# A change to a kernel

A Trainium2 kernel in Tile. Each change is traced through the code before it is run; then its result is given, and at the end why.

## The inputs

From the reference program:

~~~python
D_MODEL = 1024
BATCH = 1
SEQ = 512
DEPTH = 2
GRID_W = 64
CTX_LEN = 256
HEAD_DIM = 64
MIX_W = D_MODEL
Q_BLOCK = 128
ROPE_THETA = 10000.0
DIFF_HEADS = MIX_W // 2 // (2 * HEAD_DIM)
DIFF_QK = DIFF_HEADS * 2 * HEAD_DIM
DIFF_V = DIFF_HEADS * 2 * HEAD_DIM
GQA_HEADS = MIX_W // 2 // HEAD_DIM
GQA_KV_HEADS = max(1, GQA_HEADS // 4)
GQA_GROUP = GQA_HEADS // GQA_KV_HEADS
GQA_Q = GQA_HEADS * HEAD_DIM
GQA_KV_W = GQA_KV_HEADS * HEAD_DIM
AB_Q = DIFF_QK + GQA_Q
AB_KV = DIFF_QK + DIFF_V + 2 * GQA_KV_W
AB_OUT = DIFF_V + GQA_Q
WINDOW = 128
WIN_HEADS = MIX_W // 2 // HEAD_DIM
WIN_KV_HEADS = max(1, WIN_HEADS // 4)
WIN_GROUP = WIN_HEADS // WIN_KV_HEADS
WIN_Q = WIN_HEADS * HEAD_DIM
WIN_KV_W = WIN_KV_HEADS * HEAD_DIM
NA_HEADS = MIX_W // 2 // HEAD_DIM
NA_W = NA_HEADS * HEAD_DIM
NA_ROWS_MAX = 8
NA_COLS = 16
CD_Q = WIN_Q + NA_W
CD_KV = 2 * WIN_KV_W + 2 * NA_W
CD_OUT = WIN_Q + NA_W
N_GROUPS = 4
EXPERTS_PER_GROUP = 8
TOP_K_IN_GROUP = 2
MOE_BLOCK = 128
def setup_inputs(seed=0):
    out = dict(first_inputs(seed))
    for name, value in second_inputs(seed + 1).items():
        if name != "x":
            out[name + "_2"] = value
    return out
def setup_inputs(seed=0):
    import zlib
    import numpy as np
    out = dict(_drawn_inputs(seed))
    spreads = {}
    factors = {'mod_b': 3.254,
     'diff_lambda': 5.607,
     'diff_subln_g': 8.0,
     'gqa_qk_g': 24.886,
     'win_sink': 59.336,
     'na_rpb': 64.0,
     'moe_b_group': 28.322,
     'moe_b_router': 21.578,
     'b_alpha_2': 2.874,
     'gla_norm_g_2': 6.053,
     'b_gate_2': 8.0,
     'post_mix_g_2': 3.43,
     'pre_ffn_g_2': 3.343,
     'post_ffn_g_2': 50.572,
     'ff_conv_b_2': 4.932}
    for name, (base, spread) in spreads.items():
        noise = np.random.default_rng([zlib.crc32(name.encode()), seed]).standard_normal(out[name].shape)
        drawn = base * np.exp(spread * noise) if base else spread * noise
        out[name] = jnp.asarray(drawn.astype(out[name].dtype))
    for name, factor in factors.items():
        out[name] = (out[name] * factor).astype(out[name].dtype)
    return out
~~~

## The kernel

This version passes the check below. Parts that the changes do not touch are left out, as marked.

~~~python
import math
from contextlib import ExitStack
from itertools import chain
import numpy as np
import concourse.bass as bass
import concourse.tile as tile
from concourse import mybir
from concourse.bass import ds
from concourse.masks import make_identity
from concourse._compat import with_exitstack
F32 = mybir.dt.float32
FR = mybir.dt.float32r
BF = mybir.dt.bfloat16
I32 = mybir.dt.int32
AF = mybir.ActivationFunctionType
OP = mybir.AluOpType
# ... lines 17 to 19 left out
P = 128
D = 1024
KC = D // P
NLAT, NCTX = 512, 256
# ... lines 24 to 26 left out
LAM_INIT = 0.8 - 0.6 * math.exp(-0.3 * 0)
class Stream:
# ... lines 29 to 35 stand in the diff
        i = (len(self.raw) - self.skip) % n if n else 0
        new = [pool.tile([P, self.size], F32, name=f"raw{n + j}", bufs=1) for j in range(raws)]
        self.slots, self.skip = new + self.slots[i:] + self.slots[:i], len(self.raw)
# ... lines 39 to 51 stand in the diff
            self.raw.append(t)
# ... lines 53 to 79 stand in the diff
        y = front(i + 1) if i + 1 < n else None
        yield
        back(i, x)
        x = y
class Parts:
    def __init__(self, pool, other):
        self.pool, self.other = pool, other
    def tile(self, shape, dtype, tag, name, **kw):
        pool, tag = self.other.get(tag, (self.pool, tag))
        return pool.tile(shape, dtype, tag=tag, name=name, **kw)
class Kern:
    def __init__(self, ctx, tc, A, dbg):
        self.ctx, self.tc, self.nc, self.A, self.dbg = ctx, tc, tc.nc, A, dbg
    def run(self):
# ... lines 94 to 103 left out
        for layer, nb in ((0, 6), (1, 4)):
            with tc.tile_pool(name=f"a{layer}", bufs=1) as atp:
# ... lines 106 to 110 left out
                ring = xs.enter_context(tc.tile_pool(name=f"ex{layer}", bufs=1, side="right"))
                rt = self.route_tables(ring)
                st = Stream(self, ring, self.expert_plan(layer, rt), 4, 3)
# ... lines 114 to 117 left out
            with tc.tile_pool(name=f"er{layer}", bufs=1) as more:
# ... lines 119 to 125 left out
    def mm3(self, out, lh, ll, rh, rl, start, stop):
        nc = self.nc
# ... lines 128 to 136 stand in the diff
        t = pool.tile([P, n], F32, tag="rs_t", name="rs_t")[:parts]
        m = pool.tile([P, n], F32, tag="rs_m", name="rs_m")[:parts]
        i = pool.tile([P, n], I32, tag="rs_i", name="rs_i")[:parts]
        nc.vector.tensor_scalar(i, v.bitcast(I32), 1, None, op0=OP.logical_shift_right)
        nc.vector.tensor_scalar(y.bitcast(I32), i, -1.0, float(0x5F3759DF), op0=OP.mult, op1=OP.add)
        nc.vector.tensor_scalar_mul(m, v, -0.5)
        for _ in range(3):
# ... lines 144 to 150 left out
    def consts(self):
        nc, tc, ctx, A = self.nc, self.tc, self.ctx, self.A
        cp = ctx.enter_context(tc.tile_pool(name="cp", bufs=1))
# ... lines 154 to 156 left out
    def first_consts(self):
        nc, tc, A = self.nc, self.tc, self.A
        self.cp = cp = self.res_stack.enter_context(tc.tile_pool(name="c1", bufs=1, side="right"))
        self.tri = cp.tile([P, P], BF, name="tri")
        with tc.tile_pool(name="c1t", bufs=1) as tp:
# ... lines 162 to 166 left out
        self.iota_r = cp.tile([P, P], F32, name="iota_r")
        nc.gpsimd.iota(self.iota_r, pattern=[[1, P]], base=0, channel_multiplier=0, allow_small_or_imprecise_dtypes=True)
# ... lines 169 to 173 left out
        self.small = self.res_stack.enter_context(tc.tile_pool(name="small", bufs=2, side="right"))
        self.mcol = cp.tile([P, 2, 2, KC, 2], F32, name="mcol")
    def silu_c(self, ps, pool):
        nc, A, cp = self.nc, self.A, self.cp
# ... lines 178 to 182 left out
        pt = ps.tile([P, 512], F32, tag="aux", name="pt")
        self.transpose(pt[:, :16], sr)
        self.c2 = cp.tile([P, KC, 2, 2], FR, name="c2")
        c2 = pt[:, :16].rearrange("p (w k) -> p k w", w=2)
# ... lines 187 to 201 stand in the diff
            yield
        return pm
    def first_mods(self, st, pool, ps):
        nc, A = self.nc, self.A
        pc = ps.tile([P, KC, 8], F32, tag="aux", name="pc")
        for j in (1, 0):
            row = pool.tile([5, D], F32, tag="row", name="row")
            nc.gpsimd.dma_start(row[4:5], A["mod_b"][0:1, j * D:(j + 1) * D])
            pm = yield from self.mod_products(st, ps)
            for n in range(2):
                nc.scalar.activation(row[:4, n * 512:(n + 1) * 512], pm[n], AF.Copy)
            for k in range(KC):
                self.transpose(pc[:, k, :5], row[:, k * P:(k + 1) * P])
            t = pool.tile([P, KC, 5], F32, tag="cols", name="cols")
            nc.scalar.activation(t, pc[:, :, :5], AF.Copy)
# ... lines 217 to 223 stand in the diff
        def fetch(out, ap):
# ... lines 225 to 231 stand in the diff
                g, b = small("mg"), small("mbb")
# ... lines 233 to 248 stand in the diff
                nc.vector.tensor_scalar_mul(t, t, 1.0 / ALPHA)
# ... lines 250 to 260 left out
                    pc = ps.tile([P, 2, 2, KC], F32, tag="aux", name="pc")
# ... lines 262 to 264 left out
    def normed(self, pool, x, out, eps):
        nc = self.nc
        st = pool.tile([P, 2, 6], F32, tag="ln_st", name="ln_st")
# ... lines 268 to 281 left out
            t = ps.tile([P, 4, P], F32, tag="aux", name="pt")
# ... lines 283 to 312 left out
            t = ps.tile([P, 3, P], F32, tag="aux", name="t")
# ... lines 314 to 317 left out
    def project(self, st, W, b, aT, pm, c0=0):
        for k in range(KC):
            if len(W) <= k // 2:
                W.append(st.get(ahead=st.bufs - 4))
            h, l = W[k // 2]
            tok = slice(b * P, (b + 1) * P)
# ... lines 324 to 330 stand in the diff
    def put_k(self, dh, dl, c):
        self.nc.scalar.activation(dh, c, AF.Copy)
        self.nc.vector.tensor_sub(dl, c, dh)
    def rope_to(self, dst, t, src, cs):
        nc = self.nc
        c, s = cs[:, 0], cs[:, 1]
# ... lines 337 to 340 left out
    def mixer_ab(self, atp):
        nc, tc, A, cp = self.nc, self.tc, self.A, self.cp
        NT, NB = NLAT + NCTX, 6
        with ExitStack() as es:
# ... lines 345 to 348 left out
            mp = ent(tc.tile_pool(name="m0m", bufs=1))
            tbl = ent(tc.tile_pool(name="m0t", bufs=1))
            qp = ent(tc.tile_pool(name="m0q", bufs=2))
            xl = op_.tile([P, 6, NT], F32, tag="oT", name="xl").rearrange("p a t -> p (a t)")
            xc = qp.tile([P, 6, NT], F32, tag="QK", name="xc").rearrange("p a t -> p (a t)")
            x = [(xl if b < 4 else xc)[:, b % 4 * D:(b % 4 + 1) * D] for b in range(NB)]
            xs = ExitStack()
# ... lines 356 to 369 stand in the diff
                    nc.sync.dma_start(x[b], A["x"][0, b * P:(b + 1) * P] if b < 4 else A["ctx"][0, (b - 4) * P:(b - 3) * P])
            xs.close()
            wp = ent(tc.tile_pool(name="m0w", bufs=1))
            st = Stream(self, wp, plan, 4, 6, 768)
            nlam = cp.tile([P, 1], F32, name="nlam")
            with tc.tile_pool(name="m0l", bufs=1) as lp:
# ... lines 376 to 396 left out
                rt = tbl.tile([P, 4, 2, 2, 64], F32, tag="rt", name="rt")
# ... lines 398 to 414 left out
                        t = ps.tile([P, 3, P], F32, tag="aux", name="t")
# ... lines 416 to 422 left out
            def project(u):
# ... lines 424 to 430 left out
                Q = QK[:, 0:nq]
# ... lines 432 to 440 left out
                    pm = ps.tile([P, 512], F32, tag="mm", name="pm")
# ... lines 442 to 498 left out
                    po = ps.tile([P, 512], F32, tag="aux", name="po")
# ... lines 500 to 511 left out
                        t = ps.tile([P, 3, P], F32, tag="aux", name="t")
# ... lines 513 to 525 left out
            def attend_gqa(u):
# ... lines 527 to 536 left out
                def back(i, p):
# ... lines 538 to 540 left out
                    po = ps.tile([P, 512], F32, tag="aux", name="po")
# ... lines 542 to 544 left out
                    rows, ch, tok = slice(o0, o0 + 64), 4 + (u - 4) * 2 + h // 2, slice(b * P, (b + 1) * P)
# ... lines 546 to 552 left out
                for i in range(4 * NB):
# ... lines 554 to 557 left out
                    if u == 5 and i % 4 == 0:
                        self.split(o[0][:, i // 4], o[1][:, i // 4], oT[:, i // 4])
            o = []
            first = project(0)
            for b in range(NB):
# ... lines 563 to 580 stand in the diff
        NT, NB = NLAT + NCTX, 6
        W = 80
        with ExitStack() as es:
            ent = es.enter_context
            op_ = ent(tc.tile_pool(name="m1o", bufs=1))
# ... lines 586 to 601 stand in the diff
            qp = ent(tc.tile_pool(name="m1q", bufs=2))
            t = op_.tile([P, 7 * NLAT], F32, tag="oT", name="t_o")
            ys, at = [t[:, i * D:(i + 1) * D] for i in range(2)], [t[:, i * 512:(i + 1) * 512] for i in (4, 5, 6)]
            t = qp.tile([P, 3584], F32, tag="QK", name="t_qk")
            gate, gain = [t[:, i * D:(i + 1) * D] for i in range(2)], t[:, 2 * D:3 * D]
            bias = qp.tile([P, D], F32, tag="VW", name="bias", bufs=1)
# ... lines 608 to 621 left out
            zero = ap.tile([P, 512], F32, tag="rp", name="zero", bufs=1)[:8]
# ... lines 623 to 633 left out
                        t = ps.tile([P, 3, P], F32, tag="aux", name="t")
# ... lines 635 to 657 left out
                    t = ps.tile([P, 3, P], F32, tag="aux", name="t")
# ... lines 659 to 661 left out
                po = ps.tile([P, 512], F32, tag="aux", name="po")
# ... lines 663 to 678 left out
                    pm = ps.tile([P, 512], F32, tag="mm", name="pm")
# ... lines 680 to 697 left out
            def attend_window(g):
                Q, K, V = ready[g]
                def front(i):
                    b, h = divmod(i, 4)
                    l0, l1 = max(0, b - 1), min(4, b + 2)
                    s0 = 512 - (l1 - l0) * P
                    q = Q[:, h, b * P:(b + 1) * P]
                    s = ps.tile([P, 768], F32, tag="s", name="s")
                    for w in range(2):
                        nc.tensor.matmul(s[:, s0:512], q, K[:, w, l0 * P:l1 * P], start=w == 0, stop=w == 1)
                    for w in range(2):
                        nc.tensor.matmul(s[:, 512:768], q, K[:, w, NLAT:NT], start=w == 0, stop=w == 1)
                    if b > 0:
                        nc.vector.tensor_add(s[:, s0:s0 + P], s[:, s0:s0 + P], wmask[:, 0])
                    if b < 3:
                        nc.vector.tensor_add(s[:, 512 - P:512], s[:, 512 - P:512], wmask[:, 1])
                    return softmax(s, s0, 768, 4 * g + h)
                def back(i, p):
                    b, h = divmod(i, 4)
                    o0 = (h % 2) * 64
                    po = values(p, [V[:, j] for j in [*range(max(0, b - 1), min(4, b + 2)), 4, 5]], o0)
                    nc.scalar.activation(oT[o0:o0 + 64, g * 2 + h // 2, b * P:(b + 1) * P], po, AF.Copy)
                yield from piped(16, front, back)
# ... lines 721 to 725 left out
                KX = qp.tile([P, 2, 2, NCTX], FR, tag="KX", name="KX")
                VX = qp.tile([P, 2, P], F32, tag="V", name="VX")
                VW = qp.tile([P, 4, 2, P], F32, tag="VW", name="VW", bufs=1)
                rp = ap.tile([P, 2, 256], F32, tag="rp", name="rp", bufs=1)
# ... lines 730 to 746 left out
                    pm = ps.tile([P, 512], F32, tag="mm", name="pm")
# ... lines 748 to 770 left out
            def attend_near(u):
                Q, K, KX, VX, VW, rp = ready[2 + u]
                nc.sync.dma_start(rp, A["na_rpb"][:, 2 * u:2 * u + 2])
                bms = {}
                def front(i):
                    g, h = divmod(i, 2)
                    if h == 0:
                        bms[g] = ap.tile([P, 2, 256], F32, tag="bm", name="bm", bufs=1)
                        nc.gpsimd.tensor_add(bms[g], rp, nmask[:, g:g + 1].to_broadcast([P, 2, 256]))
                    q = Q[:, h, g].rearrange("p r i -> p (r i)")
                    s = ps.tile([P, 768], F32, tag="s", name="s")
                    for w in range(2):
                        nc.tensor.matmul(s[:, 0:256], q, K[:, h, w, :, 16 * g:16 * g + 32], start=w == 0, stop=w == 1)
                    for w in range(2):
                        nc.tensor.matmul(s[:, 256:512], q, KX[:, h, w], start=w == 0, stop=w == 1)
                    nc.vector.tensor_add(s[:, 0:256], s[:, 0:256], bms[g][:, h])
                    return softmax(s, 0, 512, None)
                def back(i, p):
                    g, h = divmod(i, 2)
                    hs = slice(h * 64, (h + 1) * 64)
                    po = values(p, [VW[:, g, 0, hs], VW[:, g, 1, hs], VX[:, 0, hs], VX[:, 1, hs]], h * 64)
                    to = lambda t: t[hs, 4 + u, :NLAT].rearrange("p (r g i) -> p g r i", g=4, i=16)[:, g]
                    po = po.rearrange("p (r i) -> p r i", i=16)
                    if u < 3:
                        nc.scalar.activation(to(oT), po, AF.Copy)
                    else:
                        self.split(to(o[0]), to(o[1]), po)
                        if i < 7:
                            self.split(o[0][:, i, :NLAT], o[1][:, i, :NLAT], oT[:, i])
# ... lines 800 to 806 stand in the diff
                n = self.res[:, b]
                self.modulate(n, b, 1, aT, at, ps)
                if b < 4:
# ... lines 810 to 844 stand in the diff
        with ExitStack() as es:
# ... lines 846 to 863 left out
            with tc.tile_pool(name="txl", bufs=2) as lp:
# ... lines 865 to 877 left out
                def back(b, f):
                    fs = [lp.tile([P, KC, P], FR, tag="f" + x, name="f" + x, bufs=1) for x in "hl"]
                    for k0 in (0, 4):
                        t = ps.tile([P, 4, P], F32, tag="aux", name="t")
# ... lines 882 to 884 left out
                    pl = ps.tile([P, 512], F32, tag="aux", name="pl")
# ... lines 886 to 891 left out
                for n in range(2):
                    W = [st.get(), st.get()]
# ... lines 894 to 923 left out
    def tables(self, nb, lg, F, rt, rp, ps):
# ... lines 925 to 970 left out
        both = rp.tile([P, nb, 32], BF, name="both")
# ... lines 972 to 975 left out
        pp = ps.tile([P, 512], F32, tag="aux", name="pp")
# ... lines 977 to 981 left out
        pc = ps.tile([P, 512], F32, tag="aux", name="pc")
# ... lines 983 to 1007 left out
        nc.vector.tensor_copy(rt["reg"][:, 0], base[0:1])
        nc.vector.tensor_copy(rt["reg"][:, 1], pc[0:1, :32])
        rank = rt["rank"]
        for k in range(2):
            nc.vector.tensor_mul(t, oh[:, k], ppv)
            red(rank[:, k, :nb], t, OP.add)
        bt = rp.tile([P, 2, nb, 32], F32, name="bt")
        for k, w in enumerate((w1, w2)):
            nc.vector.tensor_mul(bt[:, k], oh[:, k], bc(w, 32))
# ... lines 1017 to 1027 stand in the diff
        tile_ = lambda name, *sh: rp.tile(list(sh), F32, name=name)
        t = tile_("okt", P, nb, 32)
        for k in range(2):
            nc.vector.tensor_mul(t, oh[:, k], self.iota_r[:, None, 0:32].to_broadcast([P, nb, 32]))
            e = tile_(f"oke{k}", P, nb)
            nc.vector.tensor_reduce(e, t, axis=AX.X, op=OP.add)
            nc.vector.scalar_tensor_tensor(rt["key"][:, k, :nb], e, 1024.0, rt["rank"][:, k, :nb], op0=OP.mult, op1=OP.add)
            nc.vector.tensor_copy(rt["val"][:, k, :nb, 0], self.tok1[:, :nb])
            nc.vector.tensor_scalar_add(rt["val"][:, k, :nb, 1], pos[:, k], 1.0)
            nc.vector.tensor_copy(rt["val"][:, k, :nb, 2], ws[k])
        p = ps.tile([P, 512], F32, tag="aux", name="po")
# ... lines 1039 to 1044 left out
        n = tile_("on", 32, 1)
# ... lines 1046 to 1048 left out
        p = ps.tile([P, 512], F32, tag="aux", name="po")
        nc.tensor.matmul(p[:32, 0:1], self.tri[:32, :32], nbf, start=True, stop=True)
        first = tile_("ofirst", 32, 1)
        nc.vector.tensor_copy(first, p[:32, 0:1])
        last = tile_("olast", 32, 1)
# ... lines 1054 to 1062 left out
        p = ps.tile([P, 512], F32, tag="aux", name="po")
        pv = p[:, :3 * (nj + 1)].rearrange("p (a j) -> p a j", a=3)
        nc.tensor.matmul(p[:, :3 * (nj + 1)], self.ones_b[:32], r.rearrange("p a j -> p (a j)"), start=True, stop=True)
        nc.vector.tensor_scalar(rt["je"][0:1, :nj], pv[0:1, 0, :nj], 31.0, None, op0=OP.min)
        nc.vector.tensor_copy(rt["je"][0:1, 15:16], pv[0:1, 2, 0:1])
        t = tile_("oj", P, nj)
        nc.vector.tensor_sub(t, self.iota_r[:, 0:nj], pv[:, 1, :nj])
        nc.vector.tensor_scalar(t, t, 1.0, 128.0, op0=OP.add, op1=OP.mult)
# ... lines 1071 to 1088 stand in the diff
        nc, tc, A = self.nc, self.tc, self.A
        nt = nb * P
        with ExitStack() as es:
            ent = es.enter_context
            ps = ent(tc.tile_pool(name="exps", bufs=2, space=PSUM))
            xg1 = ent(tc.tile_pool(name="exg", bufs=1))
            xp = ent(tc.tile_pool(name="exx", bufs=2))
            xg = [xg1.tile([P, D], F32, name=f"xg{i}") for i in range(3)]
# ... lines 1097 to 1104 left out
            def rows(e, move):
                with tc.issue_after(st.last):
                    start, n = (nc.values_load(rt["reg"][0:1, i, e:e + 1], engines=[mybir.EngineType.SP],
                                               min_val=0, max_val=2 * nt) for i in range(2))
                    done = []
# ... lines 1110 to 1120 left out
            def gather(x, gi):
                nc.gpsimd.indirect_dma_start(out=x, out_offset=None, in_=self.f_d[:nt],
                                             in_offset=bass.IndirectOffsetOnAxis(ap=gi, axis=0),
                                             bounds_check=nt - 1, oob_is_err=False)
            def turn(x):
                xs = [xp.tile([P, KC, P], FR, tag="x" + v, name="x" + v) for v in "hl"]
                for i in (0, 4):
                    t = ps.tile([P, 4, P], F32, tag="t", name="t")
                    for j in range(4):
                        self.transpose(t[:, j], x[:, (i + j) * P:(i + j + 1) * P])
                    self.split(xs[0][:, i:i + 4], xs[1][:, i:i + 4], t)
                return xs
            def up(xs, W):
                pms = []
                for i in range(2):
                    pm = ps.tile([P, 512], F32, tag=f"u{i}", name="pm")
                    for k in range(KC):
                        if k % 4 == 0:
                            w = W()
                        self.mm3(pm, xs[0][:, k], xs[1][:, k], w[0][:, k % 4], w[1][:, k % 4], k == 0, k == KC - 1)
                    pms.append(pm)
                sg = xp.tile([P, 512], F32, tag="sg", name="sg")
                nc.scalar.activation(sg, pms[0], AF.Silu)
                nc.vector.tensor_mul(sg, sg, pms[1])
                return sg
            def turn_up(sg):
                t = ps.tile([P, 4, P], F32, tag="t", name="t")
                for j in range(4):
                    self.transpose(t[:, j], sg[:, j * P:(j + 1) * P])
                gs = [xp.tile([P, 4, P], FR, tag="g" + v, name="g" + v) for v in "hl"]
                self.split(*gs, t)
                return gs
            def down(gs, W, sw):
                ys = xp.tile([P, D], F32, tag="ys", name="ys")
                pms = [ps.tile([P, 512], F32, tag="y", name="py") for _ in range(2)]
                for k in range(4):
                    if k % 2 == 0:
                        w = W()
                    for n in range(2):
                        c = slice(n * 512, (n + 1) * 512)
                        self.mm3(pms[n], gs[0][:, k], gs[1][:, k], w[0][:, k % 2, c], w[1][:, k % 2, c], k == 0, k == 3)
                for n in range(2):
                    c = slice(n * 512, (n + 1) * 512)
                    nc.scalar.activation(ys[:, c], pms[n], AF.Copy, scale=sw)
                    if layer == 1:
                        nc.gpsimd.tensor_mul(ys[:, c], ys[:, c], gate[:, c])
                return ys
            for e in range(2):
                fetch(e)
            E = mybir.EngineType
            get = lambda: st.get(ahead=2)
            with tc.manual_schedule(engines={E.PE, E.Activation, E.DVE}):
                xs, gs = turn(xg[0]), None
                for e in range(33):
# ... lines 1175 to 1180 stand in the diff
                    if gs:
                        ys = down(gs, get, rt["sw"][:, e - 1:e])
                    if e < 32:
                        gs_ = turn_up(sg)
# ... lines 1185 to 1187 left out
                    if e in range(4, 4 + 2 * nb, 2):
                        r = self.res[:, e // 2 - 2]
                        nc.gpsimd.tensor_mul(r, r, gb[:, 0])
# ... lines 1191 to 1224 stand in the diff
                        extra(js[-1] + 1)
            extra(0)
    def products(self, layer, out, b, k, add):
        kw = {"compute_op": OP.add} if add else {}
        self.nc.gpsimd.indirect_dma_start(out=out, out_offset=None, in_=self.y_d[:2 * (NLAT if layer else NLAT + NCTX)],
                                          in_offset=bass.IndirectOffsetOnAxis(ap=self.pos[:, k, b:b + 1], axis=0), **kw)
    def combine(self, layer, b, y=None, gate=None):
# ... lines 1232 to 1252 left out
    def turned(self, n, b, hT, pt):
        for k0 in (0, 4):
# ... lines 1255 to 1258 left out
            self.split(hT[0][:, k0:k0 + 4, tok], hT[1][:, k0:k0 + 4, tok], t)
    def second(self):
        nc, tc, A = self.nc, self.tc, self.A
        w_in = A["w_in_2"][0]
        plan = []
# ... lines 1264 to 1273 stand in the diff
            for c in (1552, 2064, 2576):
                cols(w_in, c + c0, 256)
        for h in range(4):
            if h % 2 == 0:
# ... lines 1278 to 1284 stand in the diff
                cols(A["w_branch_2"][0, g], d * 256, 256)
        rows(A["w_mix_out_2"][0], 2)
        for c in range(0, 22 * P, 256):
            cols(A["w_ff_gate_2"][0], c, 256)
            cols(A["w_ff_up_2"][0], c, 256)
        rows(A["w_ff_down_2"][0], 2)
        with tc.tile_pool(name="sbw", bufs=1) as wp:
# ... lines 1292 to 1294 left out
        pm = self.ps.tile([P, 512], F32, tag="mm", name="pm")
# ... lines 1296 to 1298 left out
    def proj(self, w, tok, pm, c=0):
# ... lines 1300 to 1302 left out
    def second_body(self):
        nc, tc, A = self.nc, self.tc, self.A
        ws, proj_T = self.ws, self.proj_T
        with ExitStack() as es:
# ... lines 1307 to 1311 left out
            self.hTl = hTl = hp.tile([P, KC, 512], FR, tag="hl", name="hTl")
            with tc.tile_pool(name="sbx", bufs=2) as xp:
# ... lines 1314 to 1329 left out
                    self.turned(n, b, (hTh, hTl), lambda: ps.tile([P, 4, P], F32, tag="aux", name="pt"))
# ... lines 1331 to 1337 left out
                return tuple(pool.tile([P, 4, 512], FR, name=f"y{x}") for x in "hl")
# ... lines 1339 to 1347 left out
            if "s_yT" in self.dbg:
                with tc.tile_pool(name="sbd", bufs=1) as dp:
# ... lines 1350 to 1371 left out
                            pb = ps.tile([P, 512], F32, tag="mm", name="pb")
# ... lines 1373 to 1430 left out
    def out_rows(self, lhs, kc, gname, dst, xp, then=None):
        nc, tc, A = self.nc, self.tc, self.A
# ... lines 1433 to 1468 left out
        nc, A = self.nc, self.A
# ... lines 1470 to 1504 left out
                pm = ps.tile([P, 512], F32, tag="mm", name="pm")
# ... lines 1506 to 1509 left out
        nc, tc, A = self.nc, self.tc, self.A
# ... lines 1511 to 1541 left out
                pa = ps.tile([P, 2, 256], F32, tag="aux", name="pa")
# ... lines 1543 to 1565 left out
                        pe = ps.tile([P, 3, P], F32, tag="aux", name="pe")
# ... lines 1567 to 1578 left out
                        Pl = g2.tile([P, 512], F32, tag="P", name="Pl")
# ... lines 1580 to 1588 left out
                        pg = ps.tile([P, 512], F32, tag="aux", name="pg")
# ... lines 1590 to 1597 left out
                ko = g2.tile([P, 4, P], F32, tag="P", name="ko")
                nc.vector.tensor_mul(ko, blk(k), EX[:, 8])
                pt = ps.tile([P, 512], F32, tag="aux", name="pt")
# ... lines 1601 to 1618 left out
                    pz = ps.tile([P, 512], F32, tag="aux", name="pz")
# ... lines 1620 to 1631 left out
                sq = g2.tile([P, 4, P], F32, tag="P", name="sq")
# ... lines 1633 to 1644 left out
                pt = ps.tile([P, 512], F32, tag="aux", name="pt")
# ... lines 1646 to 1649 left out
        nc, tc, A = self.nc, self.tc, self.A
# ... lines 1651 to 1683 left out
            def project(h):
                QK = {}
                if h % 2:
                    V = ready[h - 1][0]
                else:
                    V = dp.tile([P, 3, 4, 256], F32, tag="V", name="V", bufs=2)
                ready[h] = V, QK
                for g in range(3 if h % 2 == 0 else 0):
                    w = ws.get()
                    for b in range(0, 4, 2):
                        pm = ps.tile([P, 512], F32, tag="mm", name="pm")
                        for i in range(2):
                            proj(w, slice((b + i) * P, (b + i + 1) * P) if g == 0 else slice(b + i, 512, 4), pm, i * 256)
                        nc.scalar.activation(V[:, g, b:b + 2], pm.rearrange("p (b e) -> p b e", b=2), AF.Copy)
                        yield
                for g in range(3):
                    w = ws.get()
                    for qk in range(2):
                        pm = proj_T(w, qk * P)
                        xs = d2.tile([P, 512], F32, tag="xs", name="xs")
                        nc.scalar.activation(xs[0:64], pm[64:128], AF.Copy, scale=sc if qk == 0 else 1.0)
                        nc.scalar.activation(xs[64:128], pm[0:64], AF.Copy, scale=sc if qk == 0 else 1.0)
                        o = dp.tile([P, 512], F32, tag=f"qk{g}{qk}", name="qk", bufs=2)
                        if qk == 0:
                            nc.vector.scalar_tensor_tensor(o, pm, sc, cos, op0=OP.mult, op1=OP.mult)
                        else:
                            nc.vector.tensor_mul(o, pm, cos)
                        nc.gpsimd.tensor_mul(xs, xs, sin)
                        nc.gpsimd.tensor_add(o, o, xs)
                        QK[g, qk] = o
                        yield
# ... lines 1715 to 1737 left out
                        t = ps.tile([P, 3, P], F32, tag="aux", name="t")
# ... lines 1739 to 1741 left out
                    po = ps.tile([P, 512], F32, tag="aux", name="po")
# ... lines 1743 to 1757 left out
def body(es, tc, A, dbg=None):
# ... lines 1759 to 1797 left out
    row = k // 32 - p // 16 + 7
# ... lines 1799 to 1807 left out
    arrays, A = {}, {}
    for name, a in data.items():
        arrays["in_" + name] = a
        A[name] = nc.dram_tensor("in_" + name, a.shape, mybir.dt.from_np(a.dtype), kind="ExternalInput").ap()
# ... lines 1812 to 1816 left out
~~~

## The check

Each version is built for the chip and then run in the instruction-level simulator with its race detector on. The run must end, and the outputs must be finite and agree with the reference within bounds. A version can fail by a data race, a semaphore race, a deadlock, NaN or inf, wrong values, a read of memory that it has not written, or a refusal by the build. The simulator fills memory that was never written with NaN and refuses most reads of bytes that still belong to an earlier tile. Tile gives a tile its slot at its first write; tiles of one tag take their slots in the order in which the code first writes them, while other ready work may be reordered; a deadlock over slots is found when the kernel is built. The race detector takes semaphore waits and drains, with what follows from them, as order. Queue order serves between TensorE's matmuls and transposes, except in the row-tile case below; on another engine it does not order a compute instruction's write after an earlier compute instruction's read, whatever the distance. It also counts as data races, when nothing orders them, two engines on one PSUM bank and 32-partition quadrant, reads included; two matmuls from different row tiles of one tiling mode into one bank and quadrant; and two Pool instructions in which different Q7 cores both read or both write the same 16 partitions, the cores being counted from each operand's start partition. A wait on an engine's compute instruction covers its earlier compute instructions. Most reads of SBUF or PSUM bytes last written under another tensor's name are refused, padding included.

## Change 1, to the kernel above

~~~diff
--- before.py
+++ after.py
@@ -29,7 +29,7 @@
     def __init__(self, kern, pool, plan, raws, bufs, size=2048):
         self.kern, self.pool, self.plan, self.bufs, self.size = kern, pool, plan, bufs, size
         self.raw, self.done, self.used = [], [], 0
-        self.slots = []
+        self.slots, self.last = [], None
         self.more(pool, raws)
     def more(self, pool, raws):
         n = len(self.slots)
@@ -39,13 +39,15 @@
         self.load()
     def load(self):
         while len(self.raw) < min(len(self.plan), len(self.done) + len(self.slots)):
-            srcs, cond, _ = self.plan[len(self.raw)]
-            k, n = srcs[0].shape[1], sum(s.shape[2] for s in srcs)
-            t = self.slots[(len(self.raw) - self.skip) % len(self.slots)]
-            t = t[:, :k * n].rearrange("p (k n) -> p k n", k=k)
-            c = 0
-            with self.kern.tc.issue_after(self.last) if cond else ExitStack():
-                kw = {"cond": cond()} if cond else {}
+            srcs, *cond = self.plan[len(self.raw)]
+            with self.kern.tc.issue_after(self.last) if cond and self.last else ExitStack():
+                if callable(srcs):
+                    srcs = srcs()
+                kw = {"cond": cond[0]()} if cond else {}
+                k, n = srcs[0].shape[1], sum(s.shape[2] for s in srcs)
+                t = self.slots[(len(self.raw) - self.skip) % len(self.slots)]
+                t = t[:, :k * n].rearrange("p (k n) -> p k n", k=k)
+                c = 0
                 for s in srcs:
                     self.last = self.kern.nc.sync.dma_start(t[:, :, c:c + s.shape[2]], s, **kw).ins
                     c += s.shape[2]
@@ -53,27 +55,23 @@
     def get(self, ahead=1):
         i = self.used
         while len(self.done) < min(len(self.plan), i + ahead + 1):
-            t, engine = self.raw[len(self.done)], self.plan[len(self.done)][2]
+            t = self.raw[len(self.done)]
             hl = []
             for x in "hl":
                 v = self.pool.tile([P, self.size], FR, tag="w" + x, name="w" + x, bufs=self.bufs)
                 hl.append(v[:, :t.shape[1] * t.shape[2]].rearrange("p (k n) -> p k n", k=t.shape[1]))
-            self.kern.split(*hl, t, engine)
+            self.kern.split(*hl, t)
             self.done.append(hl)
             self.load()
         self.used += 1
         return self.done[i]
 def both(main, fill, each=1, times=1):
-    fill = iter(fill)
     for i, _ in enumerate(main):
         if i % each == each - 1:
             for _ in range(times):
                 next(fill, None)
     for _ in fill:
         pass
-def some(steps, n):
-    for _, x in zip(range(n), steps):
-        yield x
 def piped(n, front, back):
     x = front(0)
     for i in range(n):
@@ -128,9 +126,9 @@
         nc.tensor.matmul(out, lh, rh, start=start, stop=False)
         nc.tensor.matmul(out, lh, rl, start=False, stop=False)
         nc.tensor.matmul(out, ll, rh, start=False, stop=stop)
-    def split(self, h, l, x, engine=None):
+    def split(self, h, l, x):
         self.nc.scalar.activation(h, x, AF.Copy)
-        (engine or self.nc.vector).tensor_sub(l, x, h)
+        self.nc.vector.tensor_sub(l, x, h)
     def rsqrt(self, pool, v, n, parts=P):
         nc = self.nc
         y = pool.tile([P, n], F32, tag="rs_y", name="rs_y")[:parts]
@@ -187,15 +185,19 @@
         self.split(self.c2[:, :, 0], self.c2[:, :, 1], c2)
     def mod_plan(self, layer, rows, n):
         w = self.A["mod_w"][layer]
-        return [([w[k * P:(k + 1) * P, c:c + n].rearrange("(k p) n -> p k n", p=P)], None, None if n == D else self.nc.gpsimd)
+        return [([w[k * P:(k + 1) * P, c:c + n].rearrange("(k p) n -> p k n", p=P)],)
                 for j in rows for k in range(KC) for c in range(j * D, (j + 1) * D, n)]
-    def mod_products(self, st, ps):
-        pm = [ps.tile([P, 512], F32, tag="mm", name="pm")[:4] for _ in range(2)]
+    def mod_products(self, st, ps, tag="mm"):
+        if tag == "mm":
+            pm = [ps.tile([P, 512], F32, tag="mm", name="pm")[:4] for _ in range(2)]
+        else:
+            t = ps.tile([P, 2, 512], F32, tag=tag, name="pm")
+            pm = [t[:4, n] for n in range(2)]
         for k in range(KC):
             c = self.c2[:, k].rearrange("p x w -> p (x w)")
             for n in range(2):
                 if n == 0 or st.size < D:
-                    h, l = st.get(ahead=min(4, st.bufs - 1))
+                    h, l = st.get()
                 i = slice(n * 512, (n + 1) * 512) if st.size >= D else slice(0, 512)
                 self.nc.tensor.matmul(pm[n], c, h[:, 0, i], start=k == 0, stop=False)
                 self.nc.tensor.matmul(pm[n][:2], c[:, :2], l[:, 0, i], start=False, stop=k == KC - 1)
@@ -217,7 +219,7 @@
             m = self.mcol[:, 0, j]
             nc.vector.scalar_tensor_tensor(m, t[:, :, 0:2], float(j), t[:, :, 2:4], op0=OP.add, op1=OP.add)
             nc.vector.tensor_add(m, m, t[:, :, 4:5].to_broadcast([P, KC, 2]))
-    def mod_rows(self, rows, st, pool, ps):
+    def mod_rows(self, layer, rows, st, pool, ps, tag="mm"):
         nc, A = self.nc, self.A
         small = lambda name, n=1: pool.tile([16, n, P], F32, tag=name, name=name)
         half = lambda ap: ap.rearrange("(k p) -> k p", p=P)
@@ -225,7 +227,7 @@
             for w in range(2):
                 nc.gpsimd.dma_start(out[8 * w:8 * w + 8, 0], half(ap))
         flat = lambda ap: ap.rearrange("w (k p) -> (w k) p", p=P)
-        for layer, j in rows:
+        for j in rows:
             bias = small("mb")
             fetch(bias, A["mod_b"][layer, j * D:(j + 1) * D])
             if j in (0, 3):
@@ -233,16 +235,16 @@
                 l, i = (0, 1) if j == 0 else (layer, 0)
                 fetch(g, A["ln_g"][l, i])
                 fetch(b, A["ln_b"][l, i])
-            pm = yield from self.mod_products(st, ps)
+            pm = yield from self.mod_products(st, ps, tag)
+            row = pool.tile([4, D], F32, tag="row", name="row")
+            for n in range(2):
+                nc.scalar.activation(row[:, n * 512:(n + 1) * 512], pm[n], AF.Copy)
             raw = self.raw_d[layer * 6 + j]
-            for n in range(2):
-                row = pool.tile([4, 512], F32, tag="row", name="row")
-                nc.scalar.activation(row, pm[n], AF.Copy)
-                nc.gpsimd.dma_start(raw[:, n * 512:(n + 1) * 512], row)
+            nc.gpsimd.dma_start(raw, row)
             hl = small("mhl", 2)
             for x in range(2):
                 nc.gpsimd.dma_start(hl[:, x], flat(raw[2 * x:2 * x + 2]))
-            t = small("ms") if j in (1, 4) else hl[:, 0:1]
+            t = small("ms" if j in (1, 4) else "mt")
             nc.vector.scalar_tensor_tensor(t, hl[:, 0:1], 1.0 if j in (1, 4) else 0.0, hl[:, 1:2], op0=OP.add, op1=OP.add)
             nc.vector.tensor_add(t, t, bias)
             if j in (2, 5):
@@ -324,7 +326,7 @@
             self.mm3(pm[:, c0:384], aT[0][:, k, tok], aT[1][:, k, tok], h[:, k % 2, c0:], l[:, k % 2, c0:], k == 0, k == KC - 1)
     def unit_plan(self, w, cols):
         w = w.rearrange("(k p) n -> p k n", p=P)
-        return [([w[:, k:k + 2, c:c + n] for c, n in cols], None, None) for k in range(0, KC, 2)]
+        return [([w[:, k:k + 2, c:c + n] for c, n in cols],) for k in range(0, KC, 2)]
     def put_q(self, dst, c):
         self.nc.scalar.activation(dst, c, AF.Copy)
         self.nc.vector.tensor_sub(dst[64:], c[64:], dst[64:])
@@ -356,14 +358,12 @@
             xp = xs.enter_context(tc.tile_pool(name="m0x", bufs=1))
             self.silu_c(ps, xp)
             first = Stream(self, xp, self.mod_plan(0, (1, 0), D), 6, 3, D)
-            plan, rows = [], ((0, 2), (0, 4), (0, 3), (0, 5), (1, 1), (1, 0))
+            plan = []
             for u in range(6):
                 g = u - 4
                 plan += self.unit_plan(A["ab_w_in"][0], [(u * P, P), (1024 + u * P, P), (1536 + u * P, P)] if u < 4 else
                                        [(512 + g * 256, 256), (2048 + g * 64, 64), (2176 + g * 64, 64)])
-                if u:
-                    plan += self.mod_plan(rows[u - 1][0], rows[u - 1][1:], 512)
-            plan += self.mod_plan(rows[5][0], rows[5][1:], 512)
+            plan += self.mod_plan(0, (2, 4, 3, 5), 512) + self.mod_plan(1, (1, 0), 512)
             for i, _ in enumerate(self.first_mods(first, xp, ps)):
                 if 8 <= i < 8 + NB:
                     b = i - 8
@@ -563,18 +563,16 @@
                 at = [ap.tile([P, 768], F32, tag="p0", name="at", bufs=2)[:, :512] for _ in range(2)]
                 self.modulate(x[b], b, 0, aT, at, ps)
                 next(first)
-            both(first, ())
-            mods = self.mod_rows(rows, st, mp, ps)
+            both(first, iter(()))
             oT = op_.tile([P, 6, NT], F32, tag="oT", name="oT")
             for u in range(6):
                 if u == 5:
                     o += [atp.tile([P, KC, NT], FR, tag=x, name="o" + x) for x in "hl"]
-                fill = chain(project(u + 1) if u < 5 else (), some(mods, 8))
+                fill = project(u + 1) if u < 5 else chain(self.mod_rows(0, (2, 4, 3, 5), st, mp, ps), self.mod_rows(1, (1, 0), st, mp, ps))
                 if u < 4:
-                    both(attend_diff(u), fill, 1, 3)
+                    both(attend_diff(u), fill)
                 else:
-                    both(attend_gqa(u), fill, 1)
-            both(mods, ())
+                    both(attend_gqa(u), fill, *((4, 1) if u < 5 else (1, 2)))
         return o
     def mixer_cd(self, atp):
         nc, tc, A, cp = self.nc, self.tc, self.A, self.cp
@@ -586,16 +584,15 @@
             aT = [atp.tile([P, KC, NT], FR, tag=x, name="aT" + x) for x in "hl"]
             ps = ent(tc.tile_pool(name="m1ps", bufs=2, space=PSUM))
             wp = ent(tc.tile_pool(name="m1w", bufs=1))
-            plan, rows = [], ((1, 2), (1, 4), (1, 3), (1, 5))
+            plan = []
             for g in range(2):
                 plan += self.unit_plan(A["cd_w_in"][0], [(g * 256, 256), (1024 + g * 64, 64), (1152 + g * 64, 64)])
+                if g == 0:
+                    plan += self.mod_plan(1, (2, 4, 3, 5), 512)
             for u in range(4):
                 c = u * P
                 plan += self.unit_plan(A["cd_w_in"][0], [(512 + c, P), (1280 + c, P), (1792 + c, P)])
-                if u:
-                    plan += self.mod_plan(1, rows[u - 1][1:], 512)
-            plan += self.mod_plan(1, rows[3][1:], 512)
-            st = Stream(self, wp, plan, 3, 5, 768)
+            st = Stream(self, wp, plan, 4, 5, 768)
             vn_d = self.dramp.tile([8, W, 512], F32, name="vn_d")
             cpool = ent(tc.tile_pool(name="m1c", bufs=1))
             ap = ent(tc.tile_pool(name="m1p", bufs=2))
@@ -800,7 +797,10 @@
                 yield from piped(8, front, back)
             Ws = [st.get() for _ in range(4)]
             first = project_window(0, Ws)
+            mods = self.mod_rows(1, (2, 4, 3, 5), st, Parts(cpool, {"row": (qp, "KX"), "mhl": (qp, "KX"), "mt": (qp, "KX")}), ps, "s")
             self.combine(0, 0, ys[0], gate[0])
+            for _ in range(16):
+                next(mods)
             for b in range(NB):
                 if b + 1 < NB:
                     self.combine(0, b + 1, ys[(b + 1) % 2], gate[int(b + 1 >= 4)])
@@ -810,35 +810,43 @@
                     nc.gpsimd.tensor_mul(n, n, gain)
                     nc.gpsimd.tensor_add(n, n, bias)
                 next(first)
-            both(first, ())
-            mods = self.mod_rows(rows, st, cpool, ps)
+                for _ in range(2):
+                    next(mods, None)
+            both(first, mods)
             oT = op_.tile([P, KC - 1, NLAT], F32, tag="oT", name="oT")
             o = []
             for u in range(6):
                 if u == 5:
                     o += [atp.tile([P, KC, NT], FR, tag=x, name="o" + x) for x in "hl"]
+                fill = iter(()) if u == 5 else project_window(1) if u == 0 else project_near(u - 1)
                 if u < 2:
-                    both(attend_window(u), project_near(0) if u else project_window(1), 2)
+                    both(attend_window(u), fill, 3)
                 else:
-                    both(attend_near(u - 2), chain(project_near(u - 1) if u < 5 else (), some(mods, 8)), 1, 2)
-            both(mods, ())
+                    both(attend_near(u - 2), fill)
         return o
     def expert_plan(self, layer, rt):
         A = self.A
         w_out = A["ab_w_out" if layer == 0 else "cd_w_out"][0].rearrange("(k p) n -> p k n", p=P)
-        plan = [([w_out[:, k:k + 4, n:n + 512]], None, None) for n in (0, 512) for k in (0, 4)]
+        plan = [([w_out[:, k:k + 4, n:n + 512]],) for n in (0, 512) for k in (0, 4)]
         def w13(e):
-            return [([A[w][layer, e].rearrange("(k p) n -> p k n", p=P)[:, k:k + 4]], has_rows(e), None)
+            return [([A[w][layer, e].rearrange("(k p) n -> p k n", p=P)[:, k:k + 4]], *has_rows(e))
                     for w in ("moe_w1", "moe_w3") for k in (0, 4)]
         def has_rows(e):
             reg = lambda: self.nc.values_load(rt["reg"][0:1, 1, e:e + 1], engines=[mybir.EngineType.SP], min_val=0, max_val=768) > 0
-            return reg if e > 2 else None
+            return (reg,) if e > 2 else ()
         for e in range(33):
             if e < 32:
                 plan += w13(e)
             if e:
-                plan += [([A["moe_w2"][layer, e - 1].rearrange("(k p) n -> p k n", p=P)[:, k:k + 2]], has_rows(e - 1), None) for k in (0, 2)]
+                plan += [([A["moe_w2"][layer, e - 1].rearrange("(k p) n -> p k n", p=P)[:, k:k + 2]], *has_rows(e - 1)) for k in (0, 2)]
+        for j in range(2):
+            plan += self.extra_plan(layer, rt, j)
         return plan
+    def extra_plan(self, layer, rt, j):
+        load = lambda i, most: self.nc.values_load(rt["je"][0:1, i:i + 1], engines=[mybir.EngineType.SP], min_val=0, max_val=most)
+        piece = lambda name, k, n: lambda: [self.A[name][layer, ds(load(j, 31), 1)][0].rearrange("(k p) n -> p k n", p=P)[:, k:k + n]]
+        more = lambda: load(15, 15) > j
+        return [(piece(name, k, 4), more) for name in ("moe_w1", "moe_w3") for k in (0, 4)] + [(piece("moe_w2", k, 2), more) for k in (0, 2)]
     def to_experts(self, layer, nb, o, st, rt):
         nc, tc, A, res = self.nc, self.tc, self.A, self.res
         nw = 2 if nb > 4 else 1
@@ -1017,11 +1025,13 @@
         pl = ps.tile([P, 512], F32, tag="aux", name="psl")
         for b in range(nb):
             for k in range(2):
-                a = rp.tile([P, P], F32, tag="am", name="am", bufs=3)
+                a = rp.tile([P, P], F32, tag="am", name="am", bufs=2)
                 nc.vector.tensor_scalar(a, self.iota_r, rank[:, k, b:b + 1], None, op0=OP.is_equal)
                 nc.tensor.matmul(pl[:, :32], a, bt[:, k, b], start=b == 0 and k == 0, stop=b == nb - 1 and k == 1)
         nc.vector.tensor_copy(rt["sw"], pl[:, :32])
         self.overflow_tables(nb, rt, oh, pos, (w1, w2), cum[:, nb], rp, ps)
+        for j in range(2):
+            self.extra_slots(nb, rt, j, rt["ex"][j], rp, ps.tile([P, 512], F32, tag="aux", name="pe"))
     def overflow_tables(self, nb, rt, oh, pos, ws, total, rp, ps):
         nc = self.nc
         nj = self.n_extra(nb)
@@ -1071,18 +1081,25 @@
         nc.vector.scalar_tensor_tensor(rt["jk"][:, :nj], pv[:, 0, :nj], 1024.0, t, op0=OP.mult, op1=OP.add)
     def n_extra(self, nb):
         return 2 * nb * P // 129
-    def slot_tables(self, pl, gi, si, sw, rp):
+    def extra_slots(self, nb, rt, j, out, rp, p):
         nc = self.nc
+        gi, si, sw = out
+        for b in range(nb):
+            for k in range(2):
+                a = rp.tile([P, P], F32, tag="am", name="am", bufs=2)
+                nc.vector.tensor_scalar(a, self.iota_r, rt["jk"][:, j:j + 1], rt["key"][:, k, b:b + 1], op0=OP.add, op1=OP.is_equal)
+                nc.tensor.matmul(p[:, :3], a, rt["val"][:, k, b], start=b == 0 and k == 0, stop=b == nb - 1 and k == 1)
         t = rp.tile([P, 2], F32, tag="st", name="st")
-        nc.vector.tensor_scalar(t, pl[:, 0:2], 0.0, 1e6, op0=OP.is_equal, op1=OP.mult)
-        nc.vector.scalar_tensor_tensor(gi, pl[:, 0:1], -1.0, t[:, 0:1], op0=OP.add, op1=OP.add)
-        nc.vector.scalar_tensor_tensor(si, pl[:, 1:2], -1.0, t[:, 1:2], op0=OP.add, op1=OP.add)
-        nc.vector.tensor_copy(sw, pl[:, 2:3])
+        nc.vector.tensor_scalar(t, p[:, 0:2], 0.0, 1e6, op0=OP.is_equal, op1=OP.mult)
+        nc.vector.scalar_tensor_tensor(gi, p[:, 0:1], -1.0, t[:, 0:1], op0=OP.add, op1=OP.add)
+        nc.vector.scalar_tensor_tensor(si, p[:, 1:2], -1.0, t[:, 1:2], op0=OP.add, op1=OP.add)
+        nc.vector.tensor_copy(sw, p[:, 2:3])
     def route_tables(self, pool):
         return {
             "lg": pool.tile([P, 6, 36], F32, name="rt_lg"), "rank": pool.tile([P, 2, 6], F32, name="rt_rank"),
             "reg": pool.tile([1, 2, 32], I32, name="rt_reg"), "sw": pool.tile([P, 32], F32, name="rt_sw"),
             "key": pool.tile([P, 2, 6], F32, name="rt_key"), "val": pool.tile([P, 2, 6, 3], F32, name="rt_val"),
+            "ex": [[pool.tile([P, 1], t, name=f"rt_ex{j}{i}") for i, t in enumerate((I32, I32, F32))] for j in range(2)],
             "je": pool.tile([1, 16], I32, name="rt_je"), "jk": pool.tile([P, 16], F32, name="rt_jk"),
         }
     def experts(self, layer, nb, st, rt):
@@ -1175,6 +1192,8 @@
                     if e < 32:
                         if e + 2 < 32:
                             fetch(e + 2)
+                        else:
+                            gather(xg[(e + 2) % 3], rt["ex"][e - 30][0])
                         sg = up(xs, get)
                         if e + 1 < 32:
                             xs = turn(xg[(e + 1) % 3])
@@ -1191,34 +1210,23 @@
                         nc.gpsimd.tensor_add(r, r, gb[:, 1])
             nex = nc.values_load(rt["je"][0:1, 15:16], min_val=0, max_val=self.n_extra(nb))
             def slots(j):
-                p = ps.tile([P, 512], F32, tag="y", name="pj")
-                for b in range(nb):
-                    for k in range(2):
-                        a = xp.tile([P, P], F32, tag="sg", name="aj")
-                        nc.vector.tensor_scalar(a, self.iota_r, rt["jk"][:, j:j + 1], rt["key"][:, k, b:b + 1],
-                                                op0=OP.add, op1=OP.is_equal)
-                        nc.tensor.matmul(p[:, :3], a, rt["val"][:, k, b], start=b == 0 and k == 0, stop=b == nb - 1 and k == 1)
-                gi = xp.tile([P, 1], I32, tag="gi", name="gi")
-                si = xp.tile([P, 1], I32, tag="si", name="si")
-                sw = xp.tile([P, 1], F32, tag="sw", name="sw")
-                self.slot_tables(p, gi, si, sw, xp)
-                gather(xg[j % 3], gi)
-                return si, sw
+                out = [xp.tile([P, 1], t, tag=f"ex{i}", name="ex") for i, t in enumerate((I32, I32, F32))]
+                self.extra_slots(nb, rt, j, out, xp, ps.tile([P, 512], F32, tag="y", name="pj"))
+                gather(xg[(32 + j) % 3], out[0])
+                return out
             def extra(j):
                 js = [i for i in (j, j + 1) if i < self.n_extra(nb)]
                 with tc.If(nex > j):
-                    plan = []
-                    for i in js:
-                        e = nc.values_load(rt["je"][0:1, i:i + 1], engines=[mybir.EngineType.SP], min_val=0, max_val=31)
-                        w = lambda name: A[name][layer, ds(e, 1)][0].rearrange("(k p) n -> p k n", p=P)
-                        plan += [([w(x)[:, k:k + 4]], None, None) for x in ("moe_w1", "moe_w3") for k in (0, 4)]
-                        plan += [([w("moe_w2")[:, k:k + 2]], None, None) for k in (0, 2)]
-                    s = Stream(self, st.pool, plan, 0, st.bufs)
-                    s.slots = st.slots
-                    s.load()
-                    tables = [slots(i) for i in js]
-                    for i, (si, sw) in zip(js, tables):
-                        y = down(turn_up(up(turn(xg[i % 3]), s.get)), s.get, sw)
+                    if j == 0:
+                        s, tables = st, rt["ex"]
+                        s.last = None
+                    else:
+                        s = Stream(self, st.pool, sum((self.extra_plan(layer, rt, i) for i in js), []), 0, st.bufs)
+                        s.slots = st.slots
+                        s.load()
+                        tables = [slots(i) for i in js]
+                    for i, (_, si, sw) in zip(js, tables):
+                        y = down(turn_up(up(turn(xg[(32 + i) % 3]), s.get)), s.get, sw)
                         nc.gpsimd.indirect_dma_start(out=self.y_d[:2 * nt], out_offset=bass.IndirectOffsetOnAxis(ap=si, axis=0),
                                                      in_=y, in_offset=None, bounds_check=2 * nt - 1, oob_is_err=False)
                     if js[-1] + 1 < self.n_extra(nb):
@@ -1264,10 +1272,10 @@
         def cols(w, c0, n):
             for c in range(c0, c0 + n, 256):
                 m = min(256, c0 + n - c)
-                plan.append(([w[:, c:c + m].rearrange("(k p) n -> p k n", p=P)], None, None))
+                plan.append(([w[:, c:c + m].rearrange("(k p) n -> p k n", p=P)],))
         def rows(w, step):
             for k in range(0, w.shape[0], step * P):
-                plan.append(([w[k:k + step * P].rearrange("(k p) n -> p k n", p=P)], None, None))
+                plan.append(([w[k:k + step * P].rearrange("(k p) n -> p k n", p=P)],))
         for c0, n in ((0, 512), (1536, 16), (512, 512), (1024, 512)):
             cols(w_in, c0, n)
         for c0 in (0, 256):
@@ -1278,7 +1286,7 @@
                 for c in (6160, 6672, 7184):
                     cols(w_in, c + h * P, 256)
             for cs in ((3088, 4624), (3600, 5136), (4112, 5648)):
-                plan.append(([w_in[:, c + h * P:c + (h + 1) * P].rearrange("(k p) n -> p k n", p=P) for c in cs], None, None))
+                plan.append(([w_in[:, c + h * P:c + (h + 1) * P].rearrange("(k p) n -> p k n", p=P) for c in cs],))
         for d in range(4):
             for g in range(3):
                 cols(A["w_gate_2"][0], g * D + d * 256, 256)
~~~

### Trace

1. The hunks in order.
- `Stream`: `last` starts as None, plan entries become `(srcs, *cond)`, `srcs` may be callable, and the per-entry engine goes.
- `get`/`split`: the low half always goes on `nc.vector`. `both` no longer calls `iter(fill)`. `some` goes.
- `mod_products`: optional PSUM tag, `st.get()` with ahead=1. `mod_rows`: `layer` argument, one `[4, D]` row, one DMA to `raw_d`, new tag "mt".
- `mixer_ab`: the mod entries move to the end of the plan and run at u == 5.
- `mixer_cd`: mods run beside `project_window(0)` on PSUM tag "s", with SBUF tags sent to `qp` "KX". `Stream` gets 4 raws.
- `expert_plan`: twelve extra entries. `extra_slots` fills `rt["ex"]`, and gathers move to e = 30 and 31.
- `extra(0)` consumes `st`. Later extras use a new `Stream`.
- `second`: one-tuples.

2. Plan tuples. `srcs, *cond = self.plan[...]` gives `cond == []` for `(list,)`, and `has_rows` returns `()` or `(reg,)`. The extra entries are `(lambda, more)`. Every printed plan builder has the new form, and `get` no longer reads index [2], so unpacking is consistent.

3. `both` without `iter`: does any caller pass a non-iterator? The calls pass `iter(())`, a generator, or `chain(...)`. `next` works on each of these.

4. Stream order in `mixer_ab`. The plan is units 0..5 and then 32*2 + 16*2 = 96 mod entries. `project(5)` drains as fill at u = 4, before the mods start at u = 5, so gets meet entries in plan order. Each mod k takes two gets, since `st.size` is 768 < D, and the plan has two 512-wide pieces per k. Rows (2, 4, 3, 5) and (1, 0) match the plan, and 1 comes before 0 inside its call.

5. Stream order in `mixer_cd`. Unit 0 is 4 entries, taken by `Ws`. Then come 64 mod entries, then unit 1. `project_window(0, Ws)` does not get again, because W already holds 4. `both(first, mods)` drains mods before `project_window(1)`. Order holds.

6. Can the weight slots deadlock? bufs = 5. `Ws` holds tiles 0-3 until block 5, and ahead=1 has split tile 4. The first mod get asks for tile 5 while tiles 0-4 occupy all five slots. After its split, tile 4 is read only by the k = 0, n = 0 matmuls, which wait on nothing but tile 4, `c2` and a PSUM tile. Their completion frees a slot, and tile 5 can take that free one. One slot then rotates while `Ws` is held: tile 6 waits for tile 5, and so on. Slots come from a free pool, not strictly in rotation, so `Ws` need not be released. The old ahead of `min(4, st.bufs - 1)` would have asked for four more, but waits there too would only be on earlier matmuls. No cycle.

7. Does the tag order "aux" close a cycle with this? `mod_rows` creates `pc` in "aux" under a condition in the left-out lines. Even if j = 3 took it, that would be at the 25th step, in block 4; block 5's aux tiles would follow `pc`, and `pc` depends only on mod products with the rotating slot, not on block 5. No cycle.

8. PSUM tag "s". The mods' tile `[P, 2, 512]` F32 is 4096 bytes, two banks. The existing `[P, 768]` is 3072 bytes, padded to two. The slot size is unchanged. `t[:4, 0]` and `t[:4, 1]` lie in different banks, so two `start` groups open at once do not clear each other's written bits; the Trainium skill's PSUM page says the clearing stays in one 2 KiB bank.

9. Tag "KX" in `qp`, two slots. The KX tile is 2*2*256*4 = 4096 bytes, and `row` is 1024*4 = 4096, so there is no growth. Per row: `row` takes one slot, `mhl` the other, `mt` waits for `row`'s DMA to `raw_d`. That DMA needs neither `mhl` nor `mt`. After a row with `mt`, the next `row` takes what `mhl` frees. For j = 4 `t` is "ms" in `cpool`, which survives into j = 3. The real KX tiles come with `project_near(0)`, after mods end. `raw` is written before it is read back, within tracked dependencies.

10. Space in `mixer_cd`: one more raw slot of 768*4 = 3072 bytes; `cpool` gives up `row` (2048) and `mhl` (1024). These cancel. `mp` in `mixer_ab` grows by 2 KiB + 512 bytes per buffer. The expert pools gain "am" and a few 4-byte tiles. The totals cannot be formed.

11. Extra tables. `rt["ex"]` is written in `tables` after `overflow_tables` wrote `key`, `val`, `je`, `jk`. Operands of `extra_slots` are the ones the removed `slots` used: fp32 scalars, one PSUM input per VectorE instruction, 3 output columns. The SP loads of `je` for the plan come near entry 200, when `je` exists.

12. Gathers. e = 30 fills xg[32 % 3] = xg[2], last holding expert 29; e = 31 fills xg[0], last holding expert 30, whose turn ran at e = 29. The consumer reads xg[(32+i) % 3] = 2 and 0. j = 2 and 3 use 1 and 2, refilled by `slots` first. With no overflow the indices are about 1e6, beyond the bounds check, and the rows stay as they were, already written.

13. Stream at the end of the loop. ahead=2 splits extra entries N and N+1 outside the If, even when their DMA was skipped. The raw slots are single tiles already written, so stale finite bytes are read. Inside `tc.If(nex > 0)`, `s.last = None` keeps `issue_after` from pointing outside the block, and 12 gets consume exactly the 12 extra entries. The new `Stream` with raws 0 loads nothing until `s.slots` is set. A skipped second entry yields finite products whose scatter index is out of bounds and dropped.

14. Could a DMA with both `cond` and a `ds` address, or weight tiles crossing the If, be refused? The deciding builder lines are not printed, so the verdict does not rest there.

15. Weighing: no fault is certain. The riskiest new access is mods' weight tiles while `Ws` holds four of five slots; `Stream(self, wp, plan, 4, 5, 768)` with ahead=1 leaves one rotating slot and closes it. Space and the conditional extra loads remain as residual doubt. The forecast is a pass.

Verdict before the run: it passes the check (chance of passing: 70 in 100).

### Result

The version deadlocked.

~~~text
DeadlockException: Deadlock detected!
Tile wh_15755 (needed by I-15473, BassTileConditionalBlock from kernel.py::1219) is waiting for a slot of tag 'wh' (without tag= or offset=, a tile's tag is its name) of pool 'ex0' (bufs=3); only 2 of that tag's slots are held (by wh_15056, wh_15093), but this control-flow block can't start until as many are free as its body uses.
If the tiles on a line above must be live at the same time, raise bufs= for their tag or give some of them another tag.
  line 1821, in kernel: with tile.TileContext(nc) as tc:
~~~

## Trying a fix

Line 1219 is `with tc.If(nex > j):` in `extra`. The message says this block needs `wh_15755` while `wh_15056` and `wh_15093` hold two of the three `wh` slots of `ex0`, and it waits for as many free slots as its body uses. The change appended twelve extra entries to `st.plan`: 4 + 128 + 64 = 196 entries precede them. The last two loop `get`s, with `ahead=2`, therefore split entries 196 and 197 outside `extra(0)`'s block, and only `up` inside it reads them. One free slot cannot serve a body that splits more entries, and the two held tiles are released only after that body. `wl` is alike. A repair must split all twelve inside the block. Limiting `get` there keeps the early raw loads and gathers and costs no space, unlike a larger `bufs`.

~~~diff
--- before.py
+++ after.py
@@ -1186,5 +1186,6 @@
                 fetch(e)
             E = mybir.EngineType
-            get = lambda: st.get(ahead=2)
+            end = len(st.plan) - 12
+            get = lambda: st.get(ahead=min(2, end - 1 - st.used))
             with tc.manual_schedule(engines={E.PE, E.Activation, E.DVE}):
                 xs, gs = turn(xg[0]), None
~~~

At the last loop get `st.used` is 195, so `ahead` is 0 and `done` stops at 196; every `wh` and `wl` tile written before the block is also read before it. The twelve gets inside split their own entries. No tile or byte is added. Remaining risks are conditional loads issued inside the block and faults hidden behind this one in the second mixer, where one weight slot rotates and space was never totalled. A pass is likelier than not. Chance of passing: 70 in 100.

The patched version passed the check.

The run confirms that the build ends without the slot cycle and passes the check, though the patched version was not run on a chip. The patch removes the tiles held across the block's edge and gives up splitting two entries ahead of the block. "Keeps the early raw loads" is not exact: `load` goes by `len(self.done) + len(self.slots)`, so with two fewer entries split before the block, up to two raw loads move into it. "One free slot cannot serve" is too strong: one can rotate, as in step 6; the start rule of the `If` nested in `extra(0)`'s block forbids it. "A repair must split all twelve inside" is too strong beside the message's offer to give some of the tiles another tag, which was not run.

## Why change 1 failed

The deciding rule is the message's own: a control-flow block that uses none of a tag's held tiles, here the `If` nested in `extra(0)`'s block, starts only when as many slots of the tag are free as its body uses, so a slot that is released only after the block can never be waited for. Before the change the plan ended at the regular entries, where `min(len(self.plan), i + ahead + 1)` stopped the look-ahead, and each `extra` built its own `Stream` inside its block.

On a chip. The build stops while the instructions are being ordered, so no program exists and nothing reaches a chip.

The trace in hindsight. Step 13 found the fact, "ahead=2 splits extra entries N and N+1 outside the If", but tested only whether the bytes were written and the gets numbered 12. It never counted slots across the block's edge. Step 14 asked about "weight tiles crossing the If" and dropped it as resting on unprinted builder lines. The printed `Stream(..., 4, 3)`, the `get` loop and the `tc.If` body gave the count, and the If block being scheduled as one discrete unit gave the reason for asking. The start rule is in the message.

Step 15 then named `wp` with five slots as the riskiest place, the wrong stream. Steps 6 and 12 are not contradicted by the result, and the patched version passed with both places unchanged.

To carry over. When a prefetching stream's tail is moved into a conditional block, count the slots that look-ahead takes before the block and that stay held through it, and see that `bufs` less those slots still covers the slots used by any block nested in it that uses none of those tiles. That is not the number of tiles written inside: the patched block splits twelve entries and passes with three slots, since tiles inside can reuse slots in turn.
